# A change to a kernel

A Trainium2 kernel in raw Bass. Each change is traced through the code before it is run; then its result is given, and at the end why.

## The inputs

From the reference program:

~~~python
D_MODEL = 1024
BATCH = 1
SEQ = 256
DEPTH = 2
GRID_W = 64
CTX_LEN = 256
HEAD_DIM = 64
Q_BLOCK = 128
ROPE_BASE = 10000.0
EPS = 1e-6
NEG_INF = -1e30
N_MOD = 9
FFN_RES = 0.5
D_FF = 2816
MLA_HEADS = 8
MLA_Q_RANK = 256
MLA_KV_RANK = 128
MLA_NOPE = 64
MLA_ROPE = 32
MLA_V = 64
GQA_HEADS = 8
GQA_KV_HEADS = 2
SWA_HEADS = 8
SWA_KV_HEADS = 2
WINDOW = 128
NA_HEADS = 8
NA_ROWS = 8
NA_COLS = 16
N_AB = (DEPTH + 1) // 2
N_CD = DEPTH // 2
AB_IN = MLA_Q_RANK + MLA_KV_RANK + MLA_ROPE + (GQA_HEADS + 2 * GQA_KV_HEADS) * HEAD_DIM
AB_OUT = MLA_HEADS * MLA_V + GQA_HEADS * HEAD_DIM
CD_IN = (SWA_HEADS + 2 * SWA_KV_HEADS) * HEAD_DIM + 3 * NA_HEADS * HEAD_DIM
CD_OUT = (SWA_HEADS + NA_HEADS) * HEAD_DIM
kernel_name = 'hybrid_mla_gqa_swa_na_macaron_dit'
_drawn_inputs = setup_inputs
def setup_inputs(seed: int = 0) -> dict:
    key = jax.random.key(seed)
    ks = jax.random.split(key, 24)
    f32 = jnp.float32
    def nrm(k, shape, fan_in, s=1.0):
        return jax.random.normal(k, shape, f32) * (s * fan_in ** -0.5)
    def gain(k, shape):
        return 1.0 + 0.1 * jax.random.normal(k, shape, f32)
    return {
        'x': jax.random.normal(ks[0], (BATCH, SEQ, D_MODEL), f32),
        'c': jax.random.normal(ks[1], (BATCH, D_MODEL), f32),
        'ctx': jax.random.normal(ks[2], (BATCH, CTX_LEN, D_MODEL), f32),
        'c_ctx': jax.random.normal(ks[3], (D_MODEL,), f32),
        'ada_w': nrm(ks[4], (DEPTH, D_MODEL, N_MOD * D_MODEL), D_MODEL, 0.5),
        'ada_b': 0.02 * jax.random.normal(ks[5], (DEPTH, N_MOD * D_MODEL), f32),
        'norm_g': gain(ks[6], (DEPTH, 6, D_MODEL)),
        'ffn_w_gate': nrm(ks[7], (DEPTH, 2, D_MODEL, D_FF), D_MODEL),
        'ffn_w_up': nrm(ks[8], (DEPTH, 2, D_MODEL, D_FF), D_MODEL),
        'ffn_w_down': nrm(ks[9], (DEPTH, 2, D_FF, D_MODEL), D_FF),
        'ab_w_in': nrm(ks[10], (N_AB, D_MODEL, AB_IN), D_MODEL),
        'mla_q_norm': gain(ks[11], (N_AB, MLA_Q_RANK)),
        'mla_w_uq': nrm(ks[12], (N_AB, MLA_Q_RANK, MLA_HEADS * (MLA_NOPE + MLA_ROPE)), MLA_Q_RANK),
        'mla_kv_norm': gain(ks[13], (N_AB, MLA_KV_RANK)),
        'mla_w_ukv': nrm(ks[14], (N_AB, MLA_KV_RANK, MLA_HEADS * (MLA_NOPE + MLA_V)), MLA_KV_RANK),
        'gqa_q_norm': gain(ks[15], (N_AB, HEAD_DIM)),
        'gqa_k_norm': gain(ks[16], (N_AB, HEAD_DIM)),
        'ab_w_out': nrm(ks[17], (N_AB, AB_OUT, D_MODEL), AB_OUT),
        'cd_w_in': nrm(ks[18], (N_CD, D_MODEL, CD_IN), D_MODEL),
        'swa_sink': jax.random.normal(ks[19], (N_CD, SWA_HEADS), f32),
        'na_rpb': 0.1 * jax.random.normal(ks[20], (N_CD, NA_HEADS, 2 * NA_ROWS - 1, 2 * NA_COLS - 1), f32),
        'cd_w_out': nrm(ks[21], (N_CD, CD_OUT, D_MODEL), CD_OUT),
    }
def setup_inputs(seed=0):
    import zlib
    import numpy as np
    out = dict(_drawn_inputs(seed))
    spreads = {}
    factors = {'mla_q_norm': 5.154,
     'gqa_q_norm': 7.663,
     'gqa_k_norm': 5.726,
     'swa_sink': 8.0,
     'na_rpb': 8.0}
    for name, (base, spread) in spreads.items():
        noise = np.random.default_rng([zlib.crc32(name.encode()), seed]).standard_normal(out[name].shape)
        drawn = base * np.exp(spread * noise) if base else spread * noise
        out[name] = jnp.asarray(drawn.astype(out[name].dtype))
    for name, factor in factors.items():
        out[name] = (out[name] * factor).astype(out[name].dtype)
    return out
~~~

## The kernel

This version passes the check below. Parts that the changes do not touch are left out, as marked.

~~~python
import concourse.bass as bass
from concourse import mybir
from contextlib import ExitStack
import numpy as np
F32 = mybir.dt.float32
F32R = mybir.dt.float32r
ALU = mybir.AluOpType
ACT = mybir.ActivationFunctionType
AX_X = mybir.AxisListType.X
P = 128
D = 1024
KD = D // P
LAT = 256
CTX = 256
NT = LAT + CTX
# ... lines 16 to 18 left out
EPS = 1e-6
UW = 2048
UF = UW // KD
GU_STEPS = DFF // UF
DOWN_UNITS = NF * D // UW
ADA_W = 512
ADA_CH = ADA_W // P
ADA_K = 2
ADA_PCS = KD // ADA_K
# ... lines 28 to 34 stand in the diff
QK = 96
MLA_SCALE = float(QK) ** -0.5
HD_SCALE = float(HD) ** -0.5
GRID = 64
NEG = -1e30
C_ADAB, C_NORM, C_C, C_CC, C_QN, C_KVN, C_GQ, C_GK = 0, 144, 240, 248, 256, 258, 259, 260
N_COLS = 264
K_ID, K_ONE, K_KEEP = 0, 128, 256
M_BLK, M_P64, M_P96, M_C64, M_S64, M_C96, M_S96, M_END0 = 0, 128, 256, 384, 640, 896, 1152, 1408
M_SWA, M_NA, M_END1 = 1408, 1920, 1984
def constants():
# ... lines 46 to 49 left out
    blk = np.arange(P) // HD
    m[:, M_BLK:M_BLK + P] = blk[:, None] == blk[None, :]
    for o in range(P):
        first = o % HD < HD // 2
# ... lines 54 to 63 left out
    a64, a32 = angles(HD).T, angles(32).T
# ... lines 65 to 76 left out
class Steps:
# ... lines 78 to 81 left out
    def at(self, *name):
        return self.value[name]
    def did(self, sem, instruction, *name):
        self.next += 1
        assert self.value[name] == self.next, name
        instruction.then_inc(sem, 1)
def mixer_tokens(layer, block):
    tok = []
    tiles = 4 if layer == 0 else 2
    items = [(p, e, t) for p in range(8) for e in range(2) for t in range(tiles)]
    def prep(p):
# ... lines 93 to 112 left out
        else:
            out += [("proj", "dq", p)]
# ... lines 115 to 117 left out
    if layer == 0:
        tok += [("proj", "cq", 0), ("proj", "cq", 1), ("split", 2), ("proj", "ckv", 0), ("proj", "kr", 0),
                ("split", 3), ("rank", "cq", 0), ("rank", "ckv", 0), ("rope", "kr", 0), ("dup", "kr", 0)]
        tok += [("ada", block * ADA_PCS + j) for j in range(ADA_PCS)]
        tok += [("proj", "va", t) for t in range(4)]
        tok += [("flip", block)]
    else:
        tok += [("proj", "ck", 0), ("rope", "ck", 0), ("dup", "ck", 0), ("proj", "cv", 0), ("split", 2)]
        for u in range(2):
            tok += [("proj", "dv", 2 * u), ("proj", "dv", 2 * u + 1), ("split", 3 + u)]
        for u in range(2):
            tok += [("proj", "dk", 2 * u), ("proj", "dk", 2 * u + 1), ("split", 5 + u)]
# ... lines 130 to 133 left out
    pieces = ADA_MIX[layer] * ADA_PCS
    pieces0 = extra = ADA_PCS if layer == 0 else 0
    for i in range(len(items) + 1):
        if i < len(items):
            if i % per_pair == per_pair - 1:
                waiting = prep(i // per_pair + 2) if i // per_pair + 2 < 8 else []
            tok.append(("prob", i))
            if flip is not None:
                tok.append(("flip", flip))
                flip = None
            left = (per_pair - 2 - i) % per_pair + 1
            for _ in range(-(-len(waiting) // left)):
                tok.append(waiting.pop(0))
            while flip is None and extra < min(pieces, pieces0 + -(-(i + 1) * (pieces - pieces0) // (len(items) - 8))):
                tok.append(("ada", block * ADA_PCS + extra))
# ... lines 149 to 151 left out
            if i + 2 < len(items):
                tok.append(("score", i + 2))
            tok.append(("turn", i))
        if i >= 1:
            tok.append(("value", i - 1))
            p, e, t = items[i - 1]
            if e == 1 and t == tiles - 1:
                tok.append(("out", p))
    if flip is not None:
        tok.append(("flip", flip))
    assert extra == pieces
    return tok, items
def pe_steps(t, layer):
    k = t[0]
    if k == "rank":
        return [("sum",) + t[1:]]
    if k == "norm":
        return [("sum",) + t[1:]]
    if k in ("proj", "rope", "score", "turn", "value"):
        return [t]
# ... lines 172 to 177 stand in the diff
        if k == "rank":
            out += [("hi", t[1], c) for c in range(n)]
        return out
    if k == "score":
        return [("exp", t[1])] + ([("sinkexp", t[1])] if layer == 1 and t[1] < 16 else [])
# ... lines 183 to 186 left out
    return []
def dve_steps(t, layer):
    k = t[0]
    if k == "proj":
        return [t]
# ... lines 192 to 197 stand in the diff
        return [("sin",) + t[1:], ("cos",) + t[1:], t]
    if k == "dup":
        return [t]
    if k == "score":
        out = [("bias", t[1])] if layer == 1 else []
# ... lines 203 to 208 stand in the diff
        return out + [("inv", t[1]), ("prob", t[1])]
    if k == "out":
        return [t]
    return []
def dit_kernel(nc, x, c, ctx_x, c_ctx, ada_w, ada_b, norm_g, ffn_w_gate, ffn_w_up, ffn_w_down,
# ... lines 214 to 216 left out
    with es:
        def sb(name, shape, dt=F32):
            return es.enter_context(nc.sbuf_tensor(name, shape, dt))
        def sem(name):
            return es.enter_context(nc.semaphore(name))
        X = sb("X", [P, KD, NT])
# ... lines 223 to 230 left out
        T = [sb(f"T{i}", [P, NT]) for i in range(4)]
        cst = sb("cst", [P, K_KEEP])
        cols = sb("cols", [P, N_COLS])
# ... lines 234 to 240 left out
        rcol = T[3][:, 0:NT // P]
        rinv = T[3][:, NT // P:2 * (NT // P)]
        spare = sb("spare", [P, 1])
        nmax = sb("nmax", [P, DEEP])
        psum_ = sb("psum_", [P, DEEP])
        pinv = sb("pinv", [P, DEEP])
        smax = sb("smax", [P, DEEP])
        sexp = sb("sexp", [P, DEEP])
# ... lines 249 to 260 left out
        with ExitStack() as m0:
            def sm(name, shape, dt=F32):
                return m0.enter_context(nc.sbuf_tensor(name, shape, dt))
            sm("keep0", [P, KD, 2, NT])
            mc0 = sm("mc0", [P, M_END0])
            kdup0 = [sm(f"kdup0{g}", [P, NT]) for g in range(2)]
            va = sm("va", [P, 4, 512])
            vb = sm("vb", [P, 4, P])
            cqn = sm("cqn", [P, 2, 2, NT], F32R)
            ckvn = sm("ckvn", [P, 2, NT], F32R)
            qh0 = [sm(f"qh0{i}", [P, NT]) for i in range(4)]
# ... lines 272 to 277 stand in the diff
                return m1.enter_context(nc.sbuf_tensor(name, shape, dt))
            sm("keep1", [P, KD, 2, NT])
            mc1 = sm("mc1", [P, M_END1])
            toe = sm("toe", [P, 8, 6, GRID])
            kdup1 = [sm(f"kdup1{g}", [P, NT]) for g in range(2)]
            dk = sm("dk", [P, 4, NT])
            dv = sm("dv", [P, 4, 512])
            cv = sm("cv", [P, 4, P])
            qh1 = [sm(f"qh1{i}", [P, LAT]) for i in range(2)]
            p1 = [sm(f"p1{i}", [P, NT]) for i in range(2)]
            pt1 = [sm(f"pt1{i}", [P, 4, P]) for i in range(2)]
        A = sb("A", [P, NF, 2, NT], F32R)
        probs = ([p0, T[2], T[3]], p1 + [T[2]])
        kbuf = {"bk": kh0[0], "ck": T[3]}
        pro_his = [pro_hi, wsp[1][:, :, :].rearrange("p h (k n) -> p (h k) n", n=ADA_W)]
        rows = T[0][:, 0:3 * P].rearrange("p (a b) -> p a b", a=3)
        outs = Ysb[:, 0:4, :].rearrange("p (t a) n -> p t (a n)", t=2)
        ps = [es.enter_context(nc.psum_tensor(f"ps{b}", [P, 512], F32)) for b in range(8)]
        rpb_win = nc.dram_tensor("rpb_win", (8, 7, GRID, 127), F32).ap()
# ... lines 297 to 340 left out
        x_ready = sem("x_ready")
        xd_ready = sem("xd_ready")
        ht_ready = sem("ht_ready")
        hv_ready = sem("hv_ready")
        hh_ready = sem("hh_ready")
# ... lines 346 to 351 stand in the diff
        toe_ready = sem("toe_ready")
        pe_step = sem("pe_step")
        act_step = sem("act_step")
        dve_step = sem("dve_step")
        ot_done = sem("ot_done")
# ... lines 357 to 361 left out
        for l in range(LAYERS):
            for kind in ("ffn0", "mix", "ffn1"):
                phase.append(base)
                base += 2 * GU_STEPS + DOWN_UNITS if kind != "mix" else MIX_IN[l] + 4
        phase.append(base)
# ... lines 367 to 387 left out
        for r in range(1, 6):
            ada_norm[r] = block
            block += 1
            if r % 3 == 1:
                ada_first.append(block)
                block += ADA_MIX[r // 3]
        assert ADA_PRO + block == ADA_ALL
        plans = []
        pe0 = act0 = dve0 = 0
        for l in range(LAYERS):
            toks, items = mixer_tokens(l, ada_first[l])
            pe = Steps([s for t in toks for s in pe_steps(t, l)], pe0)
            ac = Steps([s for t in toks for s in act_steps(t, l)], act0)
            dv_ = Steps([s for t in toks for s in dve_steps(t, l)], dve0)
            plans.append((toks, items, pe, ac, dv_))
            pe0, act0, dve0 = pe.end, ac.end, dv_.end
        unit_end = [
            {0: ("proj", "cq", 1), 1: ("proj", "kr", 0), 2: ("proj", "q", 7), 3: ("proj", "k", 7),
             4: ("proj", "bv", 0), 5: ("proj", "bq", 5), 6: ("proj", "bq", 7)},
            {0: ("proj", "cv", 0), 1: ("proj", "dv", 1), 2: ("proj", "dv", 3), 3: ("proj", "dk", 1),
             4: ("proj", "dk", 3), 5: ("proj", "cq", 1), 6: ("proj", "cq", 3), 7: ("proj", "dq", 5),
             8: ("proj", "dq", 7)},
        ]
        def work_order(l):
            o = []
# ... lines 413 to 418 stand in the diff
                    o.append((t, "dve", ("sin",) + t[1:]))
            return o
        work = [work_order(l) for l in range(LAYERS)]
        B_WORK, B_ADA, B_S, B_PT, B_O = (0, 1), 2, (3, 4, 5), 6, 7
        B_ADA_NORM = 6
        def work_bank(l, name):
            i = [u[0] for u in work[l]].index(name)
            return ps[B_WORK[i % len(B_WORK)]]
# ... lines 427 to 459 left out
        def _(sp):
# ... lines 461 to 469 left out
            for r, g in ((3, gqa_q_norm), (4, gqa_k_norm)):
                for h in range(2):
                    sp.dma_start(rows[r:r + 1, 2, h * HD:(h + 1) * HD], g).then_inc(rows_in, 16)
# ... lines 473 to 484 left out
            def load(n, src, k):
                dst = raw[n % 2][:, 0:src.shape[1] * src.shape[2]].rearrange("p (k n) -> p k n", k=k)
                sp.dma_start(dst, src).then_inc(w_in[n % 2], 16)
# ... lines 488 to 491 left out
            def ffn(n0, l, s):
# ... lines 493 to 495 left out
                if n0 == 0:
# ... lines 497 to 504 left out
                    with sp.Fori(0, ADA_FFN) as i:
                        for j in range(ADA_PCS):
                            sp.wait_ge(ada_mm, ADA_PCS * i + j + 1)
                            kk = ADA_K * ((2 + j) % ADA_PCS)
                            src = ada_cols[0][:, kk:kk + ADA_K, bass.ds((ADA_PRO + (2 + j) // ADA_PCS) * ADA_W + i * ADA_W, ADA_W)]
                            sp.dma_start(ada_raw[:, j % 2, :, :], src).then_inc(ada_in[j % 2], 16)
# ... lines 511 to 533 left out
            for l in range(LAYERS):
                ffn(phase[3 * l], l, 0)
                mc = (mc0, mc1)[l]
# ... lines 537 to 548 left out
                sp.dma_start(mc[:], consts[:, K_KEEP:K_KEEP + mc.shape[1]]).then_inc(mix_in, 16)
                mixer_unit(2)
                mixer_unit(3)
                for t in plans[l][0]:
# ... lines 553 to 562 left out
        def _(pool):
            def residual(b):
                w = NW_POST[b]
                for ch in range(POOL_CH):
                    pool.wait_ge(upd_ready, KD * b + ch + 1)
                    pool.tensor_tensor(X[:, ch, 0:w], X[:, ch, 0:w], Ysb[:, ch, 0:w], ALU.add).then_inc(x_ready, 1)
# ... lines 569 to 572 left out
                    pool.tensor_tensor(H[:, ch, 1, 0:w], h_whole[:, ch, 1, 0:w], H[:, ch, 0, 0:w].bitcast(F32), ALU.subtract).then_inc(hl_ready, 1)
            low(0)
            for h in range(8):
                src = bass.AP(tensor=na_rpb.tensor, offset=na_rpb.offset + h * 465 + 4 * 31 + 15 - 63,
                              ap=[[31, 7], [0, GRID], [1, 127]])
# ... lines 578 to 583 stand in the diff
            low(3)
            residual(3)
            low(4)
            pool.wait_ge(win_in, 16 * 8)
            pool.wait_ge(y_done, 8 * 4)
            for half in range(2):
                for h in range(8):
                    src = bass.AP(tensor=rpb_win.tensor,
                                  offset=rpb_win.offset + h * 7 * GRID * 127 + (1 - half) * GRID * 127 + 63,
                                  ap=[[126, GRID], [GRID * 127, 6], [1, GRID]])
                    pool.dma_start(toe[half * GRID:(half + 1) * GRID, h, :, :], src).then_inc(toe_in, 16)
# ... lines 595 to 597 left out
            for h in range(8):
                pool.tensor_tensor(toe[:, h, :, :], toe[:, h, :, :], mask, ALU.add).then_inc(toe_ready, 1)
# ... lines 600 to 603 left out
        def _(pe):
            mm = nc.tensor.matmul
            def mm3(o, w, v, start, stop):
                mm(o, w[0], v[0], start=start, stop=False)
                mm(o, w[0], v[1], start=False, stop=False)
                return mm(o, w[1], v[0], start=False, stop=stop)
            def hl(t, k, c0, c1):
                return t[:, k, 0, c0:c1], t[:, k, 1, c0:c1]
            def ada_piece(slot, j, bank, split):
                for kk in range(ADA_K):
# ... lines 614 to 616 left out
                    if split:
                        mm(o, sS[:, k, :], ada_hi[:, kk, :], start=start, stop=False)
                        last = mm(o, sS[:, k, :], ada_lo[:, slot, kk, :], start=False, stop=stop)
                    else:
                        last = mm(o, sT[:, k, :], ada_raw[:, slot, kk, :], start=start, stop=stop)
                last.then_inc(ada_mm, 1)
            def ada_fold(bank, ch, row):
                return mm(ps[bank][:, 2 * ch:2 * ch + 2], row, fold[:], start=True, stop=True)
# ... lines 625 to 628 left out
            def sum_sq(ready, used, bank, b, ch, w):
                pe.wait_ge(ready, KD * b + ch + 1)
                for t in range(w // P):
                    last = mm(ps[bank][:, t * SUM_W:(t + 1) * SUM_W], T[ch % 2][:, t * P:(t + 1) * P], ones[:, 0:SUM_W],
                              start=ch == 0 and t == 0, stop=ch == KD - 1, skip_group_check=True)
                last.then_inc(used, 1)
            def spread_inv(n, bank, w):
                pe.wait_ge(diag_ready, n)
                mm(ps[bank][:, 0:w], ones, T[2][:, 0:w], start=True, stop=True).then_inc(spread, 1)
# ... lines 638 to 727 left out
            def mixer(l, b):
                toks, items, st, ac, dv_ = plans[l]
                n0 = phase[b]
                mc = (mc0, mc1)[l]
                qh, kh, pp, pt = (qh0, kh0, probs[0], pt0) if l == 0 else (qh1, None, probs[1], pt1)
# ... lines 733 to 750 left out
                def work_free(name):
                    i = [u[0] for u in work[l]].index(name) - len(B_WORK)
                    if i >= 0:
                        _, eng, reader = work[l][i]
                        pe.wait_ge(act_step if eng == "act" else dve_step, (ac if eng == "act" else dv_).at(*reader))
                first_proj = work[l][0][0]
                for t in toks:
                    k = t[0]
                    if k == "proj":
                        work_free(t)
                        h_waits = t is first_proj
                        o = work_bank(l, t)
# ... lines 763 to 769 left out
                        elif what == "va":
                            W = use(3)
                            pe.wait_ge(dve_step, dv_.at("lo", "ckv", 0))
                            wv = [W[h][:, 0, :].rearrange("p (h e) -> p h e", e=P)[:, :, HD:P] for h in range(2)]
                            last = mm3(o[:, 0:512].rearrange("p (h e) -> p h e", e=HD),
                                       [ckvn[:, h, j * P:(j + 1) * P] for h in range(2)], wv, True, True)
                        elif what == "q":
                            W = use(2)
                            pe.wait_ge(dve_step, dv_.at("lo", "cq", 1))
# ... lines 779 to 781 left out
                        elif what == "k":
                            W = use(3)
                            pe.wait_ge(dve_step, dv_.at("lo", "ckv", 0))
                            last = mm3(o[0:HD, 0:NT], [W[h][:, 0, j * P:j * P + HD] for h in range(2)],
                                       [ckvn[:, h, :] for h in range(2)], True, True)
                        elif what in ("bk", "ck"):
                            last = features(o[:, 0:NT], use(4 if l == 0 else 0), 0, P, NT, h_waits)
                        elif what in ("bv", "cv"):
                            W = use(4 if l == 0 else 0)
                            for tt in range(4):
                                last = by_token(o[:, tt * P:(tt + 1) * P], W, P, P, tt)
                        elif what == "bq":
                            last = features(o[:, 0:NT], use(5 + (j - 4) // 2), (j % 2) * P, P, NT)
                        elif what == "dv":
                            W = use(1 + j // 2)
                            for tt in range(2):
                                last = by_token(o[:, tt * 256:(tt + 1) * 256], W, 0, 256, 2 * (j % 2) + tt)
                        elif what == "dk":
                            last = features(o[:, 0:NT], use(3 + j // 2), (j % 2) * P, P, NT)
                        elif what == "cq":
                            last = features(o[:, 0:LAT], use(5 + j // 2), (j % 2) * P, P, LAT)
                        elif what == "dq":
                            last = features(o[:, 0:LAT], use(7 + (j - 4) // 2), (j % 2) * P, P, LAT)
                        st.did(pe_step, last, *t)
                    elif k in ("rank", "norm"):
# ... lines 807 to 812 stand in the diff
                            last = mm(work_bank(l, name)[:, 0:NT], lw, T[i][:, 0:NT], start=i == 0, stop=i == n - 1)
                        st.did(pe_step, last, *name)
                    elif k == "ada":
                        pe.wait_ge(*ada_landed(t[1]))
                        if t[1] % ADA_PCS == 0:
                            pe.wait_ge(mod_ready, t[1] // ADA_PCS + 1)
# ... lines 819 to 824 left out
                    elif k == "rope":
                        work_free(t)
                        what, j = t[1:]
                        ax = work_bank(l, t)
                        if what == "q":
                            pe.wait_ge(dve_step, dv_.at("proj", "q", j))
                            last = mm(ax[0:QK, 0:LAT], mc[0:QK, M_P96:M_P96 + QK], qh[j % 4][0:QK, 0:LAT], start=True, stop=True)
                        elif what == "kr":
                            pe.wait_ge(dve_step, dv_.at("proj", "kr", 0))
# ... lines 834 to 840 stand in the diff
                        i = t[1]
                        p, e, tt = items[i]
                        if i >= DEEP:
                            pe.wait_ge(act_step, ac.at("exp", i - DEEP))
                        if l == 0 and p < 4:
                            h = 2 * p + e
                            pe.wait_ge(dve_step, max(dv_.at("rope", "q", h), dv_.at("proj", "k", h), dv_.at("dup", "kr", 0)))
                            lhs, rhs = qh[h % 4][0:QK, :], kh[h % 4][0:QK, :]
                        else:
                            g = slice(e * HD, (e + 1) * HD)
                            if l == 0 or p < 4:
                                need = ("rope", "bq" if l == 0 else "cq", p)
                                rhs = kd_[(p % 4) // 2][g, :]
                            else:
                                need = ("proj", "dq", p)
                                rhs = dk[g, p - 4, :]
                            pe.wait_ge(dve_step, dv_.at(*need))
                            lhs = qh[p % 2][g, :]
                        k0_ = 0 if tt < 2 else LAT
                        last = mm(ps[B_S[i % DEEP]][:, k0_:NT], lhs[:, tt * P:(tt + 1) * P], rhs[:, k0_:NT], start=True, stop=True)
                        st.did(pe_step, last, *t)
                    elif k == "turn":
                        i = t[1]
                        tt = items[i][2]
                        pe.wait_ge(dve_step, dv_.at("prob", i))
                        if i == 0:
                            pe.wait_ge(mod_ready, ada_norm[b] + 2)
                        if i >= 1:
                            pe.wait_ge(act_step, ac.at("turn", i - 1))
                        for kt in range(0 if tt < 2 else 2, 4):
                            last = nc.tensor.transpose(ps[B_PT][:, kt * P:(kt + 1) * P], pp[i % DEEP][:, kt * P:(kt + 1) * P], ident)
                        st.did(pe_step, last, *t)
                    elif k == "value":
                        i = t[1]
                        p, e, tt = items[i]
                        pe.wait_ge(act_step, ac.at("turn", i))
                        if e == 0 and tt == 0 and p:
                            pe.wait_ge(dve_step, dv_.at("out", p - 1))
                        if l == 0:
                            v, c0 = (va, (2 * p + e) * HD) if p < 4 else (vb, ((p - 4) // 2) * HD)
                        else:
                            v, c0 = (cv, (p // 2) * HD) if p < 4 else (dv, (2 * (p - 4) + e) * HD)
                        first = 0 if tt < 2 else 2
                        for kt in range(first, 4):
                            last = mm(ps[B_O][e * HD:(e + 1) * HD, tt * P:(tt + 1) * P], v[:, kt, c0:c0 + HD],
                                      pt[i % 2][:, kt, :], start=kt == first, stop=kt == 3)
                        st.did(pe_step, last, *t)
                pe.wait_ge(dve_step, dv_.at("out", 7))
# ... lines 889 to 950 left out
        def _(act):
            A_ = nc.scalar.activation
# ... lines 953 to 960 left out
            def post(b):
                w = NW_POST[b]
                A_(spare[:], epsc[:], ACT.Sqrt)
                for ch in range(KD):
# ... lines 965 to 967 left out
                    A_(T[ch % 2][:, 0:w], Ysb[:, ch, 0:w], ACT.Square).then_inc(sq1_ready, 1)
                act.wait_ge(sq1_used, KD * (b + 1))
                A_(rcol[:, 0:w // P], ps[SS1][:, 0:SUM_W * w // P:SUM_W], ACT.Sqrt, bias=epsc[:, 0:1], scale=1.0 / D).then_inc(root_ready, 1)
            def pre(r):
                w = NW_PRE[r]
                for ch in range(KD):
# ... lines 974 to 979 left out
                    A_(T[ch % 2][:, 0:w], X[:, ch, 0:w], ACT.Square).then_inc(sq2_ready, 1)
                act.wait_ge(sq2_used, KD * (r + 1))
                A_(rcol[:, 0:w // P], ps[SS2][:, 0:SUM_W * w // P:SUM_W], ACT.Sqrt, bias=epsc[:, 0:1], scale=1.0 / D).then_inc(root_ready, 1)
# ... lines 983 to 999 left out
                for ch in range(KD):
                    act.wait_ge(ht_ready, KD * r + ch + 1)
                    for s in range(w // LAT):
                        c_ = slice(s * LAT, (s + 1) * LAT)
                        last = A_(h_whole[:, ch, 1, c_], h_whole[:, ch, 1, c_], ACT.Identity,
                                  bias=mod[:, m0_ + ch, s:s + 1], scale=scol[:, ch, s:s + 1])
# ... lines 1006 to 1016 left out
            def gate_up(q, n0, w):
                def steps(lo_, hi_, with_ada):
                    with act.Fori(lo_, hi_) as i:
                        for j in range(2):
# ... lines 1021 to 1024 left out
                            A_(T[j][:, 0:w], ps[j][:, 0:w], ACT.Silu).then_inc(silu_done, 1)
# ... lines 1026 to 1028 left out
                        for j in range(2):
                            act.wait_ge(prod_done, q * NF + 2 * i + j + 3)
                            copy(A[:, bass.ds(2 * i + j, 1), 0, 0:w].rearrange("p a n -> p (a n)"), T[j][:, 0:w]).then_inc(ahi_done, 1)
# ... lines 1032 to 1053 left out
                    split_hi(n1 + units + 1, y_done, KD * (b + 1))
            def mixer(l, b):
                toks, items, pe, st, dv_ = plans[l]
                n0 = phase[b]
                pp, pt = probs[l], (pt0, pt1)[l]
                for t in toks:
# ... lines 1060 to 1066 stand in the diff
                            act.wait_ge(dve_step, dv_.at("proj", t[1], i if t[1] == "cq" else t[2]))
                            name = ("square", t[1], t[2], i)
                            st.did(act_step, A_(T[i][:], src[i][:], ACT.Square), *name)
                        act.wait_ge(pe_step, pe.at("sum", t[1], t[2]))
                        d_ = {"cq": 2 * P, "ckv": P}.get(t[1], HD)
                        st.did(act_step, A_(Rm[:], work_bank(l, ("sum", t[1], t[2]))[:, 0:NT], ACT.Sqrt, bias=epsc[:, 0:1], scale=1.0 / d_), "root", *t[1:])
                        if k == "rank":
                            for i in range(n):
                                act.wait_ge(dve_step, dv_.at("scaled", t[1], i))
                                dst = cqn[:, i, 0, :] if t[1] == "cq" else ckvn[:, 0, :]
                                st.did(act_step, copy(dst, src[i][:]), "hi", t[1], i)
                    elif k == "score":
                        i = t[1]
# ... lines 1080 to 1089 stand in the diff
                                                bias=nmax[:, i % DEEP:i % DEEP + 1]), "sinkexp", i)
                    elif k == "ada":
                        if (t[1] + 1) % ADA_PCS == 0:
                            ada_row(t[1] + 1, B_ADA)
                    elif k == "turn":
                        i = t[1]
                        a = 0 if items[i][2] < 2 else 2
                        act.wait_ge(pe_step, pe.at("turn", i))
                        if i >= 2:
                            act.wait_ge(pe_step, pe.at("value", i - 2))
                        st.did(act_step, copy(pt[i % 2][:, a:4, :].rearrange("p a n -> p (a n)"), ps[B_PT][:, a * P:NT]), "turn", i)
                    elif k == "out":
                        p = t[1]
                        w = NW_POST[b]
                        act.wait_ge(pe_step, pe.at("value", (p + 1) * (8 if l == 0 else 4) - 1))
                        st.did(act_step, copy(A[:, p, 0, 0:w], ps[B_O][:, 0:w]), "out", p)
            act.sem_inc(silu_done, 2)
            act.wait_ge(cols_ready, 3)
            for s, c0 in ((0, C_C), (1, C_CC)):
                A_(sT[:, :, s], cols[:, c0:c0 + KD], ACT.Silu).then_inc(s_ready, 1)
# ... lines 1110 to 1112 left out
            A_(spare[:], epsc[:], ACT.Sqrt)
# ... lines 1114 to 1134 left out
        def _(dve):
            TT, STT, TS = nc.vector.tensor_tensor, nc.vector.scalar_tensor_tensor, nc.vector.tensor_scalar
# ... lines 1137 to 1144 left out
            def ada_out(block, bank):
# ... lines 1146 to 1149 left out
                TT(mod[:, m, :], got, bias, ALU.add).then_inc(mod_ready, 1)
# ... lines 1151 to 1160 left out
            def gain(ins):
                gains[0] += 1
                ins.then_inc(gain_ready, 1)
            def post(b, inv):
# ... lines 1165 to 1182 left out
                for ch in range(POOL_CH, KD):
                    TT(X[:, ch, 0:w], X[:, ch, 0:w], Ysb[:, ch, 0:w], ALU.add).then_inc(xd_ready, 1)
            def pre(r, inv):
# ... lines 1186 to 1198 left out
                for ch in range(KD):
                    TT(h_whole[:, ch, 1, 0:w], X[:, ch, 0:w], R[:, 0:w], ALU.mult).then_inc(ht_ready, 1)
# ... lines 1201 to 1209 left out
            def gate_up(q, n0, w, l, s):
                def steps(lo_, hi_, with_ada):
                    with dve.Fori(lo_, hi_) as i:
# ... lines 1213 to 1218 left out
                        for j in range(2):
                            dve.wait_ge(up_done, q * NF + 2 * i + j + 1)
                            dve.wait_ge(silu_done, q * NF + 2 * i + j + 3)
                            TT(T[j][:, 0:w], ps[2 + j][:, 0:w], T[j][:, 0:w], ALU.mult).then_inc(prod_done, 1)
# ... lines 1223 to 1225 left out
                        for j in range(2):
# ... lines 1227 to 1229 left out
                            TT(o, T[j][:, 0:w], hi.bitcast(F32), ALU.subtract).then_inc(alo_done, 1)
# ... lines 1231 to 1250 left out
            def mixer(l, b):
                toks, items, pe, ac, st = plans[l]
                n0 = phase[b]
                mc = (mc0, mc1)[l]
                qh, kh, pp = (qh0, kh0, probs[0]) if l == 0 else (qh1, None, probs[1])
# ... lines 1256 to 1259 left out
                for t in toks:
# ... lines 1261 to 1265 left out
                    elif k == "proj":
                        o = work_bank(l, t)
                        what, j = t[1:]
                        dve.wait_ge(pe_step, pe.at(*t))
                        if what == "q":
                            if j >= 4:
                                dve.wait_ge(pe_step, pe.at("score", (j // 2 - 1) * 8 - 1))
                            last = TS(qh[j % 4][0:QK, :], o[0:QK, :], MLA_SCALE, None, ALU.mult)
                        elif what == "k":
                            if j >= 4:
                                dve.wait_ge(pe_step, pe.at("score", (j // 2 - 1) * 8 - 1))
                            last = nc.vector.tensor_copy(kh[j % 4][0:HD, :], o[0:HD, :])
                        elif (l, what) == (0, "cq"):
                            last = nc.vector.tensor_copy(qh[j][:], o[:])
                        elif what == "ckv":
                            last = nc.vector.tensor_copy(qh[2][:], o[:])
                        elif what == "kr":
                            nc.vector.memset(T[3][0:HD, 0:LAT], 0.0)
                            last = nc.vector.tensor_copy(T[3][HD:QK, :], o[0:32, :])
                        elif what == "va":
                            last = nc.vector.tensor_copy(va[:, j, :], o[:])
                        elif what in ("bk", "ck"):
                            if what == "bk":
                                dve.wait_ge(pe_step, pe.at("score", 8 * 3 - 1))
                            last = nc.vector.tensor_copy(kbuf[what][:], o[:])
                        elif what in ("bv", "cv"):
                            last = nc.vector.tensor_copy((vb if l == 0 else cv)[:, :, :].rearrange("p a n -> p (a n)"), o[:])
                        elif what == "bq":
                            if j == 4 or j == 5:
# ... lines 1295 to 1301 stand in the diff
                                                         o[:].rearrange("p (a n) -> p a n", a=2))
                        elif what == "dk":
                            last = nc.vector.tensor_copy(dk[:, j, :], o[:])
                        else:
                            if j >= 2:
# ... lines 1307 to 1312 stand in the diff
                        dve.wait_ge(act_step, ac.at("root", what, j))
# ... lines 1314 to 1322 stand in the diff
                            for i in range(n):
                                st.did(dve_step, STT(src[i][:], src[i][:], cols[:, g0 + i:g0 + i + 1], Rm[:], ALU.mult, ALU.mult),
                                       "scaled", what, i)
                            for i in range(n):
                                hi, lo_ = (cqn[:, i, 0, :], cqn[:, i, 1, :]) if what == "cq" else (ckvn[:, 0, :], ckvn[:, 1, :])
                                dve.wait_ge(act_step, ac.at("hi", what, i))
                                st.did(dve_step, TT(lo_, src[i][:], hi.bitcast(F32), ALU.subtract), "lo", what, i)
                    elif k == "rope":
                        what, j = t[1:]
                        if what in ("q", "kr"):
                            g, cc, ss = slice(HD, QK), M_C96, M_S96
                            tgt = qh[j % 4] if what == "q" else T[3]
                        else:
                            g, cc, ss = slice(0, P), M_C64, M_S64
                            tgt = kbuf.get(what, qh[j % 2])
                        dve.wait_ge(pe_step, pe.at(*t))
                        st.did(dve_step, TT(T[0][g, 0:LAT], work_bank(l, t)[g, 0:LAT], mc[g, ss:ss + LAT], ALU.mult), "sin", what, j)
                        st.did(dve_step, TT(T[1][g, 0:LAT], tgt[g, 0:LAT], mc[g, cc:cc + LAT], ALU.mult), "cos", what, j)
                        dve.wait_ge(dve_step, st.at("cos", what, j))
                        st.did(dve_step, TT(tgt[g, 0:LAT], T[0][g, 0:LAT], T[1][g, 0:LAT], ALU.add), *t)
                    elif k == "dup":
                        dve.wait_ge(dve_step, st.at("rope", *t[1:]))
                        if t[1] == "kr":
                            for i in range(4):
                                last = nc.vector.tensor_copy(kh[i][HD:QK, :], T[3][HD:QK, :])
                        else:
                            for g in range(2):
                                for half in range(2):
                                    last = nc.vector.tensor_copy(kd_[g][half * HD:(half + 1) * HD, :], kbuf[t[1]][g * HD:(g + 1) * HD, :])
                        st.did(dve_step, last, *t)
                    elif k == "score":
                        i = t[1]
                        p, e, tt = items[i]
                        k0_ = 0 if tt < 2 else LAT
                        S = ps[B_S[i % DEEP]]
                        dve.wait_ge(pe_step, pe.at(*t))
                        if l == 1:
                            if i == 16:
                                dve.wait_ge(toe_ready, 8)
                            bias = mc[:, M_SWA + tt * LAT:M_SWA + (tt + 1) * LAT] if p < 4 else \
                                toe[:, 2 * (p - 4) + e, 2 - 2 * tt + 0:6 - 2 * tt, :].rearrange("p a n -> p (a n)")
                            st.did(dve_step, TT(S[:, 0:LAT], S[:, 0:LAT], bias, ALU.add), "bias", i)
                            dve.wait_ge(dve_step, st.at("bias", i))
# ... lines 1366 to 1372 stand in the diff
                            st.did(dve_step, TS(nmax[:, i % DEEP:i % DEEP + 1], m, sinkc[:, 2 * p + e:2 * p + e + 1], -1.0, ALU.max, ALU.mult),
                                   "sinkmax", i)
                        else:
                            st.did(dve_step, nc.vector.tensor_reduce(nmax[:, i % DEEP:i % DEEP + 1], S[:, k0_:NT], AX_X, ALU.max, negate=True),
                                   "max", i)
                    elif k == "prob":
                        i = t[1]
                        k0_ = 0 if items[i][2] < 2 else LAT
                        tot = psum_[:, i % DEEP:i % DEEP + 1]
                        if l == 1 and i < 16:
                            dve.wait_ge(act_step, ac.at("sinkexp", i))
                            st.did(dve_step, TT(smax[:, i % DEEP:i % DEEP + 1], tot, sexp[:, i % DEEP:i % DEEP + 1], ALU.add), "total", i)
                            dve.wait_ge(dve_step, st.at("total", i))
                            tot = smax[:, i % DEEP:i % DEEP + 1]
                        else:
                            dve.wait_ge(act_step, ac.at("exp", i))
                        st.did(dve_step, nc.vector.reciprocal(pinv[:, i % DEEP:i % DEEP + 1], tot), "inv", i)
                        dve.wait_ge(dve_step, st.at("inv", i))
                        st.did(dve_step, TS(pp[i % DEEP][:, k0_:NT], pp[i % DEEP][:, k0_:NT], pinv[:, i % DEEP:i % DEEP + 1], None, ALU.mult), "prob", i)
                    elif k == "out":
                        p = t[1]
                        w = NW_POST[b]
                        dve.wait_ge(act_step, ac.at("out", p))
                        st.did(dve_step, TT(A[:, p, 1, 0:w], ps[B_O][:, 0:w], A[:, p, 0, 0:w].bitcast(F32), ALU.subtract), "out", p)
            nc.vector.memset(sT[:, :, 2:4], 0.0)
            nc.vector.memset(epsc[:], EPS).then_inc(zero_ready, 1)
            dve.sem_inc(prod_done, 2)
            dve.sem_inc(alo_done, 2)
            for i, (c0, n) in enumerate(((0, P), (P, P), (2 * P, 5))):
# ... lines 1402 to 1408 stand in the diff
            TT(sS[:, :, 2:4], sT[:, :, 0:2], sS[:, :, 0:2].bitcast(F32), ALU.subtract).then_inc(s_split, 1)
            for i, ch in enumerate((3, 4, 5, 6, 7, 0, 1, 2)):
                dve.wait_ge(xt_done, i + 1)
                nc.vector.tensor_copy(X[:, ch, :], ps[ch][:]).then_inc(x_loaded, 1)
            invert(1, NT)
# ... lines 1414 to 1421 left out
            bias = cols[:, 0:n].rearrange("p (a b) -> p a b", b=1).broadcast_to([P, n, 2])
            got = ps[PRO_BANKS[0]][:, 0:2 * n].rearrange("p (a b) -> p a b", b=2)
            TT(mod[:, 0:n, :], got, bias, ALU.add).then_inc(mod_ready, 1)
# ... lines 1425 to 1451 left out
def kernel(**inputs):
# ... lines 1453 to 1458 left out
    for name in _INS:
        a = _np.ascontiguousarray(inputs[name])
        arrays[f"in_{name}"] = a
        args.append(nc.dram_tensor(f"in_{name}", a.shape, _mybir.dt.from_np(a.dtype), kind="ExternalInput").ap())
    k = constants()
    arrays["in_consts"] = k
    args.append(nc.dram_tensor("in_consts", k.shape, _mybir.dt.float32, kind="ExternalInput").ap())
    args.append(nc.dram_tensor("out_0", (1, LAT, D), _mybir.dt.float32, kind="ExternalOutput").ap())
# ... lines 1467 to 1469 left out
~~~

## The check

Each version is built for the chip and then run in the instruction-level simulator with its race detector on. The run must end, and the outputs must be finite and agree with the reference within bounds. A version can fail by a data race, a semaphore race, a deadlock, NaN or inf, wrong values, a read of memory that it has not written, or a refusal by the build. The simulator fills memory that was never written with NaN and refuses most reads of bytes that still belong to an earlier tile.

## Change 1, to the kernel above

~~~diff
--- before.py
+++ after.py
@@ -28,7 +28,7 @@
 ADA_PRO = 4
 ADA_ALL = LAYERS * 9 * D // ADA_W
 ADA_FFN = 7
-ADA_MIX = (14, 6)
+ADA_MIX = (15, 5)
 DEEP = 3
 POOL_CH = 6
 HD = 64
@@ -172,6 +172,10 @@
     return []
 def act_steps(t, layer):
     k = t[0]
+    if k == "proj" and t[1] == "bq":
+        return [("square",) + t[1:] + (0,)]
+    if k == "norm" and t[1] == "bq":
+        return []
     if k in ("rank", "norm"):
         n = 2 if t[1] == "cq" else 1
         out = [("square", t[1], t[2], c) for c in range(n)] + [("root",) + t[1:]]
@@ -192,6 +196,8 @@
     if k == "rank":
         n = 2 if t[1] == "cq" else 1
         return [("inv",) + t[1:]] + [("scaled", t[1], c) for c in range(n)] + [("lo", t[1], c) for c in range(n)]
+    if k == "norm" and t[1] == "bq":
+        return [("squares",) + t[1:]]
     if k == "norm":
         return [("inv",) + t[1:], ("normed",) + t[1:]]
     if k == "rope":
@@ -203,6 +209,8 @@
         out += [("max", t[1])]
         if layer == 1 and t[1] < 16:
             out += [("sinkmax", t[1])]
+        if layer == 0 and t[1] >= 32:
+            out += [("scaledmax", t[1])]
         return out
     if k == "prob":
         out = [("total", t[1])] if layer == 1 and t[1] < 16 else []
@@ -272,6 +280,9 @@
             kh0 = [sm(f"kh0{i}", [P, NT]) for i in range(4)]
             p0 = sm("p0", [P, NT])
             Rm = sm("Rm", [P, NT])
+            ssq = sm("ssq", [P, 2, 8])
+            rq = sm("rq", [P, 2, 8])
+            mhalf = sm("mhalf", [P, 8])
             pt0 = [sm(f"pt0{i}", [P, 4, P]) for i in range(2)]
         with ExitStack() as m1:
             def sm(name, shape, dt=F32):
@@ -346,6 +357,8 @@
         hl_ready = sem("hl_ready")
         hd_ready = sem("hd_ready")
         mix_in = sem("mix_in")
+        rq_ready = sem("rq_ready")
+        mhalf_ready = sem("mhalf_ready")
         win_in = sem("win_in")
         toe_in = sem("toe_in")
         sink_in = sem("sink_in")
@@ -413,6 +426,8 @@
             for t in plans[l][0]:
                 if t[0] == "proj":
                     o.append((t, "dve", t))
+                elif t[0] == "norm" and t[1] == "bq":
+                    o.append((("sum",) + t[1:], "dve", ("squares",) + t[1:]))
                 elif t[0] in ("rank", "norm"):
                     o.append((("sum",) + t[1:], "act", ("root",) + t[1:]))
                 elif t[0] == "rope":
@@ -578,6 +593,15 @@
                 pool.dma_start(rpb_win[h], src).then_inc(win_in, 16)
             residual(0)
             low(1)
+            ac, dv_ = plans[0][3], plans[0][4]
+            pool.memset(mhalf[:], -0.5).then_inc(mhalf_ready, 1)
+            for p in range(4, 8):
+                pool.wait_ge(dve_step, dv_.at("squares", "bq", p))
+                if p == 4:
+                    pool.wait_ge(mhalf_ready, 1)
+                if p >= 6:
+                    pool.wait_ge(act_step, ac.at("exp", 8 * (p - 1) - 1))
+                pool.tensor_tensor(rq[:, p % 2, :], ssq[:, p % 2, :], mhalf[:], ALU.pow).then_inc(rq_ready, 1)
             residual(1)
             low(2)
             residual(2)
@@ -807,6 +831,12 @@
                         name = ("sum",) + t[1:]
                         work_free(name)
                         n = 2 if t[1] == "cq" else 1
+                        if t[1] == "bq":
+                            pe.wait_ge(act_step, ac.at("square", t[1], t[2], 0))
+                            for tt in range(4):
+                                last = mm(work_bank(l, name)[:, 2 * tt:2 * tt + 2], T[0][:, tt * P:(tt + 1) * P],
+                                          mc[:, M_BLK:M_BLK + P:HD], start=True, stop=True)
+                            n = 0
                         for i in range(n):
                             pe.wait_ge(act_step, ac.at("square", t[1], t[2], i))
                             lw = ones if k == "rank" else mc[:, M_BLK:M_BLK + P]
@@ -834,7 +864,7 @@
                             last = mm(ax[0:QK, 0:LAT], mc[0:QK, M_P96:M_P96 + QK], T[3][0:QK, 0:LAT], start=True, stop=True)
                         else:
                             src = kbuf.get(what, qh[j % 2])
-                            pe.wait_ge(dve_step, dv_.at("normed", what, j) if what[0] == "b" else dv_.at("proj", what, j))
+                            pe.wait_ge(dve_step, dv_.at("normed", what, j) if what == "bk" else dv_.at("proj", what, j))
                             last = mm(ax[:, 0:LAT], mc[:, M_P64:M_P64 + P], src[:, 0:LAT], start=True, stop=True)
                         st.did(pe_step, last, *t)
                     elif k == "score":
@@ -1060,7 +1090,12 @@
                     k = t[0]
                     if k == "split":
                         split_hi(n0 + t[1], pe_step, pe.at(*unit_end[l][t[1] - 2]))
-                    elif k in ("rank", "norm"):
+                    elif k == "proj" and t[1] == "bq":
+                        act.wait_ge(pe_step, pe.at("proj", "bq", t[2]))
+                        before = [u for u in toks[:toks.index(t)] if u[0] == "rope"][-1]
+                        act.wait_ge(dve_step, dv_.at(*before))
+                        st.did(act_step, A_(T[0][:], work_bank(l, ("proj", "bq", t[2]))[:], ACT.Square), "square", "bq", t[2], 0)
+                    elif k in ("rank", "norm") and t[1] != "bq":
                         n = 2 if t[1] == "cq" else 1
                         src = {"cq": [qh0[0], qh0[1]], "ckv": [qh0[2]], "bk": [kbuf["bk"]]}.get(t[1]) or [qh0[t[2] % 2]]
                         for i in range(n):
@@ -1080,10 +1115,12 @@
                         p, e, tt = items[i]
                         k0_ = 0 if tt < 2 else LAT
                         sink = l == 1 and i < 16
-                        act.wait_ge(dve_step, dv_.at("sinkmax" if sink else "max", i))
+                        scaled = l == 0 and i >= 32
+                        act.wait_ge(dve_step, dv_.at("sinkmax" if sink else "scaledmax" if scaled else "max", i))
                         if i >= DEEP:
                             act.wait_ge(pe_step, pe.at("turn", i - DEEP))
                         st.did(act_step, A_(pp[i % DEEP][:, k0_:NT], ps[B_S[i % DEEP]][:, k0_:NT], ACT.Exp, bias=nmax[:, i % DEEP:i % DEEP + 1],
+                                            scale=rq[:, p % 2, 2 * tt + e:2 * tt + e + 1] if scaled else 1.0,
                                             accum_out=psum_[:, i % DEEP:i % DEEP + 1]), "exp", i)
                         if sink:
                             st.did(act_step, A_(sexp[:, i % DEEP:i % DEEP + 1], sinkc[:, 2 * p + e:2 * p + e + 1], ACT.Exp,
@@ -1295,7 +1332,8 @@
                                 dve.wait_ge(pe_step, pe.at("score", 8 * 4 - 1) if j == 5 else pe.at("score", 8 * 3 - 1))
                             else:
                                 dve.wait_ge(pe_step, pe.at("score", (j - 1) * 8 - 1))
-                            last = nc.vector.tensor_copy(qh[j % 2][:], o[:])
+                            dve.wait_ge(act_step, ac.at("square", "bq", j, 0))
+                            last = TS(qh[j % 2][:], o[:], cols[:, C_GQ:C_GQ + 1], None, ALU.mult)
                         elif what == "dv":
                             u, half = j // 2, j % 2
                             last = nc.vector.tensor_copy(dv[:, 2 * half:2 * half + 2, u * 256:(u + 1) * 256],
@@ -1307,6 +1345,13 @@
                                 dve.wait_ge(pe_step, pe.at("score", (j - 1) * 4 - 1))
                             last = TS(qh[j % 2][:], o[:, 0:LAT], HD_SCALE, None, ALU.mult)
                         st.did(dve_step, last, *t)
+                    elif k == "norm" and t[1] == "bq":
+                        p = t[2]
+                        dve.wait_ge(pe_step, pe.at("sum", "bq", p))
+                        if p >= 6:
+                            dve.wait_ge(rq_ready, p - 5)
+                        st.did(dve_step, TS(ssq[:, p % 2, :], work_bank(l, ("sum", "bq", p))[:, 0:8], HD * EPS, None, ALU.add),
+                               "squares", "bq", p)
                     elif k in ("rank", "norm"):
                         what, j = t[1:]
                         n = 2 if what == "cq" else 1
@@ -1314,9 +1359,8 @@
                         st.did(dve_step, nc.vector.reciprocal(Rm[:], Rm[:]), "inv", what, j)
                         dve.wait_ge(dve_step, st.at("inv", what, j))
                         if k == "norm":
-                            src = kbuf.get(what, qh[j % 2])
-                            g = cols[:, C_GK:C_GK + 1] if what == "bk" else cols[:, C_GQ:C_GQ + 1]
-                            st.did(dve_step, STT(src[:], src[:], g, Rm[:], ALU.mult, ALU.mult), "normed", what, j)
+                            src = kbuf[what]
+                            st.did(dve_step, STT(src[:], src[:], cols[:, C_GK:C_GK + 1], Rm[:], ALU.mult, ALU.mult), "normed", what, j)
                         else:
                             src = [qh[0], qh[1]] if what == "cq" else [qh[2]]
                             g0 = C_QN if what == "cq" else C_KVN
@@ -1366,7 +1410,15 @@
                         if i >= DEEP:
                             dve.wait_ge(act_step, ac.at("sinkexp" if l == 1 and i - DEEP < 16 else "exp", i - DEEP))
                         sink = l == 1 and i < 16
-                        if sink:
+                        if l == 0 and i >= 32:
+                            m = smax[:, i % DEEP:i % DEEP + 1]
+                            st.did(dve_step, nc.vector.tensor_reduce(m, S[:, k0_:NT], AX_X, ALU.max), "max", i)
+                            dve.wait_ge(dve_step, st.at("max", i))
+                            if i % 8 == 0:
+                                dve.wait_ge(rq_ready, p - 3)
+                            st.did(dve_step, TS(nmax[:, i % DEEP:i % DEEP + 1], m, rq[:, p % 2, 2 * tt + e:2 * tt + e + 1], -1.0, ALU.mult, ALU.mult),
+                                   "scaledmax", i)
+                        elif sink:
                             m = smax[:, i % DEEP:i % DEEP + 1]
                             st.did(dve_step, nc.vector.tensor_reduce(m, S[:, k0_:NT], AX_X, ALU.max), "max", i)
                             dve.wait_ge(dve_step, st.at("max", i))
@@ -1402,7 +1454,6 @@
                 dve.wait_ge(rows_t, i + 1)
                 nc.vector.tensor_copy(cols[:, c0:c0 + n], ps[i][:, 0:n]).then_inc(cols_ready, 1)
             dve.wait_ge(cols_ready, 3)
-            gain(TS(cols[:, C_GQ:C_GQ + 1], cols[:, C_GQ:C_GQ + 1], HD_SCALE, None, ALU.mult))
             dve.wait_ge(consts_in, 16)
             TT(fold[:], ident[0:4, 0:2], ident[0:4, 2:4], ALU.add)
             dve.wait_ge(s_split, 1)
~~~

### Trace

1. Hunks in order.
 - `ADA_MIX` (14, 6) → (15, 5).
 - `act_steps`: a `proj bq` token gains a `square`; `norm bq` loses its ACT steps.
 - `dve_steps`: `norm bq` becomes `squares`; layer-0 scores with i >= 32 gain `scaledmax`.
 - New m0 tensors `ssq`, `rq` ([P,2,8]) and `mhalf` ([P,8]).
 - New semaphores `rq_ready`, `mhalf_ready`.
 - `work_order`: the reader of `sum bq` becomes DVE `squares`.
 - Pool: a memset and four `pow` instructions.
 - PE: four N=2 matmuls for `sum bq`; rope waits on `proj` instead of `normed` for bq.
 - ACT: squares PSUM into `T[0]`; exp takes `scale=rq`.
 - DVE: q is multiplied by `C_GQ`; `squares`; `normed` only for bk; max path uses `smax`, `rq`, `nmax`.
 - Prologue: the HD_SCALE multiply on `C_GQ` is removed.

2. ADA counts. The sum 14+6 = 15+5 = 20, so `ADA_PRO + block == ADA_ALL` still holds. Layer 0: pieces = 15*4 = 60, pieces0 = 4, 64 items. The bound is 4 + ceil((i+1)*56/56) = i+5: 5 at i=0, 35 at i=30, 60 at i=55. A pending flip is emitted after each `prob`, so one piece per item keeps up, and eight spare items follow. Layer 1: 20 pieces over 32 items, ceil((i+1)*20/24) reaches 20 at i=22. `assert extra == pieces` holds. The SP lines serving these tokens are left out; `ada_first` is derived from the same constant.

3. Space. m0 in bytes per partition: keep0 32768, mc0 5632, kdup 4096, va 8192, vb 2048, cqn 8192, ckvn 4096, qh0 8192, kh0 8192, p0 2048, Rm 2048, new 64+64+32, pt0 4096. The total is 89760. `A` is 22*2*512*4 = 90112 and overlays the same area, so 352 bytes remain under it and the peak does not grow.

4. That overlay raises a question: may `mhalf` be written while FFN 0 still reads A? The memset follows `residual(0)`, which waits `upd_ready`, and `low(1)`. The update comes after the down matmuls that read A. On the other side, FFN 1 writes A after the mixer; the pool's last pow raises `rq_ready` to 4, DVE waits 7-3 = 4 at i=56, and ACT waits on that `scaledmax`. Both edges are ordered.

5. Step lists. PE emits `("sum","bq",p)`, ACT `("square","bq",p,0)` at the proj token, DVE `squares` at norm. Each `did` call uses these names, in token order. With `n = 0` the old PE loop is skipped and `last` is the tt=3 matmul. The new ACT and DVE branches stand before, or are excluded from, the general ones. No assertion is missed.

6. PSUM of `proj bq`. ACT waits `pe.at("proj","bq",p)` and reads the bank; DVE waits `ac.at("square","bq",j,0)` before its own read. The Trainium skill's PSUM page counts ScalarE read against VectorE read on one bank and quadrant as a collision; here they are serial. The next PE use of that bank goes through `work_free`, whose reader is the DVE proj, which follows the square. The sum takes the other bank; rope returns to a bank whose reader has finished.

7. `T[0]` reuse: can the earlier square overwrite rope data? ACT waits for the last rope token before the proj, whose final TT reads `T[0]`. For p=5 that covers bq 4: DVE rope waits PE rope, which follows the PE sum reading `T[0]`; the tensor-engine page states matmuls complete in program order. After the square, DVE `sin` of rope bq waits `pe.at(rope)`, again behind the sum. A token between `proj bq` and `norm bq` that writes `T[0]` would break this, for example `norm bk` in prep(4). The prep lines are left out, so that order is not shown; `toks` is the only source, and nothing printed places bk work there.

8. Sum geometry. Stationary `T[0][:, tt*P:...]` gives output partition = token; moving columns are `M_BLK` 0 and 64, the two heads. Output columns 2*tt+e, four complete one-matmul groups in one bank. Each `start=True` clears bits but not data, and nothing accumulates later, so all eight columns stand. DVE reads exactly 0:8.

9. Arithmetic. Old factor: HD_SCALE / sqrt(ss/64 + EPS) = (1/8)*8/sqrt(ss + 64*EPS) = (ss + 64 EPS)^-0.5. The new pow gives that with `HD * EPS` added, so dropping HD_SCALE from `C_GQ` is exact. Gain applies per feature before rope, as before; rope is linear over features and rq is per token, so it commutes. rq > 0, so max(rq*S) = rq*max(S); `nmax` = -rq*max, and exp(rq*S + nmax) is the same softmax. The row of tile tt uses column 2*tt+e, matching step 8.

10. Slots of `ssq` and `rq`. Pool p=4 needs `squares 4`; p=5 slot 1; p=6 overwrites slot 0 after `exp` 8*5-1 = 39, the last of pair 4; p=7 after exp 47. The DVE reads of slot 0 precede those exps. `ssq` at p=6 waits `rq_ready` 1, at p=7 2: the pow that read the slot. First reads: i=32 waits 1, i=40 waits 2, i=56 waits 4. ACT reads rq only behind `scaledmax`.

11. Could this cycle? prep(6) starts at i=39 after `prob 39`, long behind exp 39's prerequisites; pool p=6 then needs exp 39 and squares 6, and score 48 waits rq_ready 3. All waits go to earlier tokens or earlier steps of the same token. `residual(1)` comes after the pool loop, and its inputs need the mixer's end, which the loop does not depend on. No cycle.

12. Semaphores: `rq_ready` and `mhalf_ready` are incremented by Pool only; the pool's waits on `dve_step` and `act_step` use counters each raised by one engine. `mhalf_ready` orders memset before the first pow and later ones follow.

13. Operands. Pool reads only SBUF, so PSUM is avoided. Whether GpSimd accepts `ALU.pow` with two tensors the Trainium skill does not say. A [P,1] pointer scale together with pointer bias and accumulator is allowed by the ScalarE pages. DVE's two pointers are both fp32.

14. `smax` and `nmax`: the `exp` i-3 wait precedes the reduce, and `scaledmax` waits `max`. `smax` slot i%3 was last read by `scaledmax` i-3, before that exp.

15. Removed gain. `gain_ready` counts one less, with `gains[0]` following; any wait with a fixed number would stand in lines left out. `cols` for C_GQ is still ordered by `cols_ready` 3.

16. Weighing: no printed line fails. The riskiest new access is ACT's early write of `T[0]`, closed by `act.wait_ge(dve_step, dv_.at(*before))` and, afterwards, by rope's wait on PE. What remains open is the pow operand, prep's unseen order and `gain_ready` users. The forecast is a pass.

Verdict before the run: it passes the check (chance of passing: 77 in 100).

### Result

The version passed the check.

## Why change 1 passed

A near version deadlocked:

~~~text
DeadlockException: Deadlock detected!
simulate(): machine quiescent with 30 timeline(s) still parked — deadlock:
  Core 0: ACT waits for DVE, DVE waits for ACT.
  The program has branches, so an instruction said to be still to come may never run.
  Core 0: ACT is stuck at I-7734 (EventSemaphore, just before kernel.py:1120): dve_step (Sem165) is 159 and must be >= 161. DVE I-9589 (TensorScalarPtr, kernel.py:1334) would add 1, but DVE is stuck at it; 362 more instructions would add to it.
[cut]
~~~

From that version to this one:

~~~diff
--- before.py
+++ after.py
@@ -173,6 +173,8 @@
 def act_steps(t, layer):
     k = t[0]
+    if k == "proj" and t[1] == "bq":
+        return [("square",) + t[1:] + (0,)]
     if k == "norm" and t[1] == "bq":
-        return [("square",) + t[1:] + (0,)]
+        return []
     if k in ("rank", "norm"):
         n = 2 if t[1] == "cq" else 1
@@ -1089,10 +1091,10 @@
                     if k == "split":
                         split_hi(n0 + t[1], pe_step, pe.at(*unit_end[l][t[1] - 2]))
-                    elif k == "norm" and t[1] == "bq":
+                    elif k == "proj" and t[1] == "bq":
                         act.wait_ge(pe_step, pe.at("proj", "bq", t[2]))
                         before = [u for u in toks[:toks.index(t)] if u[0] == "rope"][-1]
                         act.wait_ge(dve_step, dv_.at(*before))
                         st.did(act_step, A_(T[0][:], work_bank(l, ("proj", "bq", t[2]))[:], ACT.Square), "square", "bq", t[2], 0)
-                    elif k in ("rank", "norm"):
+                    elif k in ("rank", "norm") and t[1] != "bq":
                         n = 2 if t[1] == "cq" else 1
                         src = {"cq": [qh0[0], qh0[1]], "ckv": [qh0[2]], "bk": [kbuf["bk"]]}.get(t[1]) or [qh0[t[2] % 2]]
~~~

The riskiest place is the wait the change adds to the DVE `proj` of bq, `dve.wait_ge(act_step, ac.at("square", "bq", j, 0))`. ACT must reach that square without needing anything DVE does later. The branch `elif k == "proj" and t[1] == "bq":` puts the square in ACT's own stream at the same `proj` token. There ACT waits only for the PE projection and the last earlier `rope`, so the cross-waits point back to earlier work.

The near version had the same square under `elif k == "norm" and t[1] == "bq":`. Other tokens can stand between `proj` and `norm`. ACT then meets a `score` token first and waits for its maximum, while DVE is still held at the projection. The message shows this pair: ACT's `dve_step` is 159 and must be at least 161, and DVE is stuck at a TensorScalarPtr that would add 1. Likely 160 is the bq projection and 161 an unscaled `max`, so the score is below 32 and the projection is bq 4; the message names neither.

The rule comes from the code and the message: each engine runs its stream in token order, so a consumer's wait must not need a producer that stands behind a wait for something that consumer does only after its own wait. Moving the branch and the matching `act_steps` entry breaks the cycle.

On a chip. No chip run of this version is shown, and a pass in the simulator leaves that open.

The trace in hindsight. The forecast was right. Step 11 decided it with "All waits go to earlier tokens or earlier steps of the same token", but it never tested the new square wait by name; step 5 only noted the square at the `proj` token, and step 16 ranked `T[0]` as riskiest instead.

Step 13 is false in "DVE's two pointers are both fp32": the new `scaledmax` has one pointer, `rq`, and the immediate `-1.0`, and the bq projection has one pointer and `None`.

The space sum of 89760 against 90112 and the `rq_ready` values 1, 2 and 4 recount correctly. The pass settles, for this check, the pow operand, the unseen order in step 7 and the unseen `gain_ready` waits in step 15; steps 2, 7 and 15 rested on left-out lines.

To carry over. When a change makes one in-order engine's early step wait for another engine's new step, check at which token the second engine issues it and which waits stand before it in that stream.
